# A change to a kernel

A Trainium2 kernel in Tile for eight cores. Each change is traced through the code before it is run; then its result is given, and at the end why.

## The inputs

From the reference program:

~~~python
D_MODEL = 1024
BATCH = 1
SEQ = 256
DEPTH = 2
GRID_W = 64
NA_HEADS = 8
NA_HEAD_DIM = 64
NA_WIDTH = NA_HEADS * NA_HEAD_DIM
NA_KR_MAX = 8
NA_KW = 16
HY_WIDTH = 512
HY_SHORT = 3
HY_POS_BANDS = 16
HY_POS_DIM = 1 + 2 * HY_POS_BANDS
HY_FFN_HIDDEN = 64
HY_DECAY_TARGET = 1e-2
HY_FAST_PCT = 0.3
HY_SLOW_PCT = 1.5
HY_FILTER_SCALE = 0.03
N_BRANCHES = 2
IN_WIDTH = 3 * NA_WIDTH + 3 * HY_WIDTH + N_BRANCHES * D_MODEL
PEER_HEADS = 8
PEER_NKEYS = 128
PEER_N = PEER_NKEYS * PEER_NKEYS
PEER_DKEY = 256
PEER_TOPK = 16
PEER_CHUNK = 128
EPS = 1e-6
kernel_name = "hybrid_na_hyena_peer_encoder"
_drawn_inputs = setup_float32
def setup_float32(seed: int = 0) -> dict:
    key = jax.random.key(0)
    ks = iter(jax.random.split(key, 32))
    def nrm(shape, scale):
        return jax.random.normal(next(ks), shape, jnp.float32) * scale
    return {
        "x": nrm((BATCH, SEQ, D_MODEL), 1.0),
        "norm1_g": 1.0 + nrm((DEPTH, D_MODEL), 0.02),
        "w_in": nrm((DEPTH, D_MODEL, IN_WIDTH), D_MODEL ** -0.5),
        "gate_b": nrm((DEPTH, N_BRANCHES, D_MODEL), 0.02),
        "na_q_g": 1.0 + nrm((DEPTH, NA_HEAD_DIM), 0.02),
        "na_k_g": 1.0 + nrm((DEPTH, NA_HEAD_DIM), 0.02),
        "na_rpb": nrm((DEPTH, NA_HEADS, 2 * NA_KR_MAX - 1, 2 * NA_KW - 1), 0.02),
        "hy_conv_w": nrm((DEPTH, HY_SHORT, 3 * HY_WIDTH), HY_SHORT ** -0.5),
        "hy_conv_b": nrm((DEPTH, 3 * HY_WIDTH), 0.02),
        "hy_w1": nrm((DEPTH, HY_POS_DIM, HY_FFN_HIDDEN), HY_POS_DIM ** -0.5),
        "hy_b1": nrm((DEPTH, HY_FFN_HIDDEN), 0.02),
        "hy_freq": 1.0 + nrm((DEPTH, HY_FFN_HIDDEN), 0.02),
        "hy_w2": nrm((DEPTH, HY_FFN_HIDDEN, HY_FFN_HIDDEN), HY_FFN_HIDDEN ** -0.5),
        "hy_b2": nrm((DEPTH, HY_FFN_HIDDEN), 0.02),
        "hy_w3": nrm((DEPTH, HY_FFN_HIDDEN, 2 * HY_WIDTH), HY_FILTER_SCALE * HY_FFN_HIDDEN ** -0.5),
        "hy_bias": nrm((DEPTH, HY_WIDTH), 1.0),
        "w_up_na": nrm((DEPTH, NA_WIDTH, D_MODEL), NA_WIDTH ** -0.5),
        "w_up_hy": nrm((DEPTH, HY_WIDTH, D_MODEL), HY_WIDTH ** -0.5),
        "w_out": nrm((DEPTH, D_MODEL, D_MODEL), D_MODEL ** -0.5),
        "norm2_g": 1.0 + nrm((DEPTH, D_MODEL), 0.02),
        "peer_wq": nrm((DEPTH, D_MODEL, PEER_HEADS * PEER_DKEY), D_MODEL ** -0.5),
        "peer_subkeys": nrm((DEPTH, PEER_HEADS, 2, PEER_NKEYS, PEER_DKEY // 2), (PEER_DKEY // 2) ** -0.5),
        "peer_u": nrm((DEPTH, PEER_N, D_MODEL), D_MODEL ** -0.5),
        "peer_v": nrm((DEPTH, PEER_N, D_MODEL), D_MODEL ** -0.5),
    }
def setup_float32(seed=0):
    import zlib
    import numpy as np
    out = dict(_drawn_inputs(seed))
    spreads = {}
    factors = {'gate_b': 8.0,
     'na_q_g': 8.0,
     'na_k_g': 8.0,
     'na_rpb': 8.0,
     'hy_b1': 8.0,
     'hy_freq': 8.0,
     'hy_b2': 8.0,
     'norm2_g': 8.0,
     'peer_wq': 2.918,
     'peer_subkeys': 2.918,
     'peer_u': 3.248,
     'peer_v': 2.905}
    for name, (base, spread) in spreads.items():
        noise = np.random.default_rng([zlib.crc32(name.encode()), seed]).standard_normal(out[name].shape)
        drawn = base * np.exp(spread * noise) if base else spread * noise
        out[name] = __import__('jax').numpy.asarray(drawn.astype(out[name].dtype))
    for name, factor in factors.items():
        out[name] = (out[name] * factor).astype(out[name].dtype)
    return out
def setup_inputs():
    return {k: jnp.asarray(v).astype(jnp.bfloat16) for k, v in setup_float32(0).items()}
~~~

## The kernel

This version passes the check below. Parts that the changes do not touch are left out, as marked.

~~~python
import math
import numpy as np
import concourse.bass as bass
from concourse import mybir
F32 = mybir.dt.float32
F16 = mybir.dt.float16
BF16 = mybir.dt.bfloat16
U16 = mybir.dt.uint16
AF = mybir.ActivationFunctionType
ALU = mybir.AluOpType
AX = mybir.AxisListType
GROUPS = [list(range(8))]
MESH = ("core_a", "core_b", "hbm")
EPS = 1e-6
NEG = -30000.0
# ... lines 16 to 29 left out
def host_constants():
# ... lines 31 to 33 left out
    fwd = np.zeros((256, 4, 128))
# ... lines 35 to 52 left out
    c["mask"] = np.tile(np.where(ok, 0.0, NEG), (2, 4)).astype(np.float16)
# ... lines 54 to 64 left out
    z = np.concatenate([tt, np.cos(fr * w), -np.sin(fr * w)], axis=-1).astype(np.float32)
# ... lines 66 to 69 left out
def kernel(tc, ins, outs):
    nc = tc.nc
    out = outs[0]
    V, S, P, T = nc.vector, nc.scalar, nc.gpsimd, nc.tensor
# ... lines 74 to 80 left out
    def allgather(dst, src):
        exchange(dst, src, "R p f -> S p R f", "repeat")
    def alltoall(dst, src):
        exchange(dst, src, "R p S f -> S p R f", "rearrange")
# ... lines 85 to 89 left out
    ):
        def psum(shape, dt, name, tag="mm"):
            return pp.tile(shape, dt, name=name, tag=tag, bufs={"mm": 4, "ax": 3, "gt": 1}[tag])
        bulk = []
        def load(dst, src, after=None, depth=3):
            b_ = nc.sync.dma_start(out=dst, in_=src)
            info = mybir.DependencyInfo(mybir.DependencyClass.Sync, mybir.DependencyReason.DATA)
            if len(bulk) >= depth:
                tc.add_manual_dep(b_.ins, bulk[-depth].ins.name, info, reason="few loads in flight")
            if after is not None:
                tc.add_manual_dep(b_.ins, after.ins.name, info, reason="keep the exchange ahead of the load")
# ... lines 101 to 103 left out
        manual.__enter__()
        xin = cp.tile([32, 1024], BF16, name="xin", tag="xio")
        nc.sync.dma_start(out=xin[:], in_=ins["x"][0])
# ... lines 107 to 113 stand in the diff
        idb = cp.tile([128, 128], BF16, name="idb")
        ones = cp.tile([128, 128], F32, name="ones")
        V.memset(ones[:], 1.0)
# ... lines 117 to 120 left out
        V.tensor_copy(idb[:], id16[:])
        V.tensor_copy(id32[:], id16[:])
        GRP = (1, 3, 0, 2, 4, 5)
        def load_win(l, after=None, depth=3):
            W = wp.tile([128, 8, 6, 64], BF16, name=f"win{l}", tag="win")
            Wg = wp.tile([128, 8, 2, 128], BF16, name=f"wg{l}", tag="wg")
            src = ins["w_in"][l].rearrange("(k p) n -> p k n", p=128)
# ... lines 128 to 130 left out
        def load_wg(l, Wg, after=None):
            src = ins["w_in"][l].rearrange("(k p) n -> p k n", p=128)
            for g in range(2):
                for kh in (slice(0, 4), slice(4, 8)):
                    load(Wg[:, kh, g, :], src[:, kh, bass.ds(pid * 128 + 3072 + 1024 * g, 128)], after)
        def const_load(k, shape, dt, eng=None):
            t_ = cp.tile(shape, dt, name="s_" + k)
            (eng or nc.sync).dma_start(out=t_[:], in_=cst[k][tuple(slice(None) for _ in shape)])
            return t_
        win = {0: load_win(0, None, 6)}
# ... lines 141 to 143 left out
        for r, k in ((R_B1, "hy_b1"), (R_FR, "hy_freq"), (R_B2, "hy_b2")):
            nc.gpsimd.dma_start(out=stgf[r : r + 1, :], in_=ins[k].rearrange("l c -> (l c)").unsqueeze(0))
# ... lines 146 to 148 left out
        nc.gpsimd.dma_start(out=hw1b[:], in_=ins["hy_w1"].rearrange("l a b -> a l b"))
# ... lines 150 to 153 left out
        for l in range(2):
            nc.sync.dma_start(out=hw2b[64 * l : 64 * l + 64, l, :], in_=ins["hy_w2"][l])
        for r, k in ((R_QG, "na_q_g"), (R_KG, "na_k_g")):
            nc.sync.dma_start(out=stg[r : r + 2, 0:64], in_=ins[k][:, :])
        cws = ins["hy_conv_w"].rearrange("l j (g c) -> (l j) g c", c=512)
        cbs = ins["hy_conv_b"].rearrange("l (g c) -> l g c", c=512)
# ... lines 160 to 173 left out
        def load_brev(l, after=None):
            brev = sp.tile([128, 2, 256], BF16, name=f"brev{l}", tag="brev")
# ... lines 176 to 179 left out
        def new_wup(l):
            return wp.tile([128, 2, 8, 128], BF16, name=f"wup{l}", tag="wup")
        def load_wup(l, na, b, after=None):
            nm = ("w_up_na", "w_up_hy")[b]
            for half in range(2):
                load(na[64 * half : 64 * half + 64, b], ins[nm][l].rearrange("(h p) d -> p h d", p=64), after)
        def load_wo(l, after=None):
# ... lines 187 to 190 left out
        def load_wq(l, after=None):
# ... lines 192 to 195 left out
            load(sk[:], ins["peer_subkeys"][l, 0].rearrange("a k d -> k a d"), after)
            return wq, sk
        def norm_gather(xT, row, name, fill=lambda n: None):
            sq = sp.tile([128, 8, 32], F32, name=f"sq{name}", tag="sq")
            sr = sp.tile([128, 2, 32], F32, name=f"sr{name}", tag="sr", bufs=2)
            xg = sp.tile([128, 8, 32], F32, name=f"xg{name}", tag="xg")
            gb = lambda k: g32[:, row + k : row + k + 4].unsqueeze(2).to_broadcast([128, 4, 32])
            for h in range(2):
                kh = slice(4 * h, 4 * h + 4)
                V.tensor_mul(sq[:, kh], xT[:, kh], xT[:, kh])
                V.tensor_reduce(sr[:, h, :], sq[:, kh].rearrange("p k t -> p t k"), axis=AX.X, op=ALU.add)
            fill(0)
            pss = psum([32, 1], F32, f"pss{name}")
            for h in range(2):
                T.matmul(pss[:], sr[:, h, :], ones[:, 0:1], start=(h == 0), stop=(h == 1))
            for h in range(2):
                V.tensor_mul(xg[:, 4 * h : 4 * h + 4], xT[:, 4 * h : 4 * h + 4], gb(4 * h))
# ... lines 213 to 217 left out
            V.tensor_scalar(dg[:], id32[0:32, 0:32], rs[:], None, op0=ALU.mult)
            fill(1)
            prs = psum([128, 32], F32, f"prs{name}")
            T.matmul(prs[:], ones[0:32, :], dg[:], start=True, stop=True)
            rb = prs[:].unsqueeze(1).to_broadcast([128, 8, 32])
            v3 = lambda a: a[:].rearrange("p (k t) -> p k t", k=8)
            hi = sp.tile([128, 256], F16, name=f"hi{name}", tag="hi")
            V.tensor_mul(v3(hi), xg[:], rb)
            hf_ = sp.tile([128, 256], F32, name=f"hf{name}", tag="hnf")
            V.tensor_mul(v3(hf_), xg[:], rb)
            lo = sp.tile([128, 256], F16, name=f"lo{name}", tag="lo")
            V.tensor_sub(lo[:], hf_[:], hi[:])
            return gather2(hi, lo, name)
        def gather2(hi, lo, name):
            Hs = [sp.tile([128, 8, 256], F16, name=f"{tg}{name}", tag=tg) for tg in ("Hh", "Hl")]
            with tc.collective(replica_groups=GROUPS, shared_outs=[Hs[0][:], Hs[1][:]], sems=2) as cc:
                incs = [
                    cc.remote_dma_broadcast_einops(H_[:], src[:], remote_sem=sm, repeat="R p f -> S p R f")
                    for H_, src, sm in zip(Hs, (hi, lo), cc.sems)
                ]
                for H_, sm, inc in zip(Hs, cc.sems, incs):
                    cc.wait_inc(sm, inc, acquire=[H_[:]])
            return [H_[:].rearrange("p r (k t) -> p r k t", k=8) for H_ in Hs]
        dum = cp.tile([128, 4], F32, name="dum")
# ... lines 242 to 249 stand in the diff
        V.tensor_scalar(xdg[:], id32[0:32, 0:32], xss[:], None, op0=ALU.mult)
        psa = psum([128, 36], BF16, "psa")
        T.transpose(psa[:], stga[:], idb[0:36, 0:36])
        g32 = cp.tile([128, 32], F32, name="g32")
        V.tensor_scalar_mul(g32[:], psa[:, 0:32], 32.0)
# ... lines 255 to 258 left out
        def rsin(dst, arg, name):
            kk = sp.tile([128, 256], F32, name=f"kk{name}", tag="e1")
            V.tensor_scalar(kk[:], arg, 1.0 / (2 * math.pi), MAGIC, op0=ALU.mult, op1=ALU.add)
            V.tensor_scalar(kk[:], kk[:], -MAGIC, None, op0=ALU.add)
            rr_ = sp.tile([128, 256], F32, name=f"rr{name}", tag="e0")
            V.scalar_tensor_tensor(rr_[:], kk[:], -2 * math.pi, arg, op0=ALU.mult, op1=ALU.add)
            V.tensor_scalar(rr_[:], rr_[:], 3.1415925, -3.1415925, op0=ALU.min, op1=ALU.max)
            S.activation(dst, rr_[:], AF.Sin)
        def filter_hidden():
            p1 = psum([128, 256], F32, "hp1")
            T.matmul(p1[:], hw1[:].rearrange("p l c -> p (l c)"), zpos[:], start=True, stop=True)
            a1 = sp.tile([128, 256], F32, name="a1", tag="m0")
            V.tensor_scalar(a1[:], p1[:], vecf[:, R_B1 : R_B1 + 1], vecf[:, R_FR : R_FR + 1], op0=ALU.add, op1=ALU.mult)
            h1 = sp.tile([128, 256], F32, name="h1", tag="m1")
            rsin(h1[:], a1[:], "a")
            yield
            p2 = psum([128, 256], F32, "hp2")
            T.matmul(p2[:], hw2[:], h1[:], start=True, stop=True)
            a2 = sp.tile([128, 256], F32, name="a2", tag="m0")
            V.tensor_scalar(a2[:], p2[:], vecf[:, R_B2 : R_B2 + 1], vecf[:, R_FR : R_FR + 1], op0=ALU.add, op1=ALU.mult)
            h2 = sp.tile([128, 256], F32, name="h2", tag="h2")
            rsin(h2[:], a2[:], "b")
# ... lines 281 to 329 stand in the diff
        S.activation(vecf[:, 0:3], pstf[:, 0:3], AF.Copy)
        hw1 = cp.tile([33, 2, 64], F32, name="hw1")
        S.activation(hw1[:], hw1b[:], AF.Copy)
        hw2 = cp.tile([128, 128], F32, name="hw2")
        S.activation(hw2[:], hw2b[:].rearrange("p l c -> p (l c)"), AF.Copy)
# ... lines 335 to 341 stand in the diff
        cA = cp.tile([128, 4, 2, 64], F32, name="cA")
        cB = cp.tile([128, 4, 2, 64], F32, name="cB")
        iota16 = cp.tile([128, 16], F16, name="iota16")
        P.iota(iota16[:], [[1, 16]], base=0, channel_multiplier=0, allow_small_or_imprecise_dtypes=True)
        irep = cp.tile([128, 128, 16], F16, name="irep")
        W, Wg = win[0]
        nxt = {}
        fwd = cp.tile([128, 2, 512], F32, name="fwd")
        for i in range(2):
            load(fwd[:, i], cst["fwd"][:, i], lo_op)
        hbias = cp.tile([128, 2, 64], BF16, name="hbias")
        load(hbias[:], ins["hy_bias"][:, :].unsqueeze(0).to_broadcast([128, 2, 64]), lo_op)
        flip = cp.tile([128, 128], F16, name="flip")
        load(flip[:], cst["flip"][:, :], lo_op)
        mask = cp.tile([128, 256], F16, name="mask")
        load(mask[:], cst["mask"][:, :], lo_op)
        load_wg(0, Wg, lo_op)
        brev = load_brev(0, lo_op)
# ... lines 360 to 362 left out
        wup = new_wup(0)
        load_wup(0, wup, 1, lo_op)
        load_wup(0, wup, 0, lo_op)
# ... lines 366 to 368 left out
        def load_u(l, after=None, q0=0, q1=16):
            un = []
            for q in range(q0, q1):
                u_ = wp.tile([128, 1024], BF16, name=f"un{l}_{q}", tag=f"uv{q}")
                load(u_[:], ins["peer_u"][l, 128 * q : 128 * q + 128, :], after)
# ... lines 374 to 376 left out
        def load_v(l, after=None, vt=(), q0=0, q1=16):
            vt = list(vt)
            for q in range(q0, q1):
                v_ = wp.tile([128, 1024], BF16, name=f"v{l}_{q}", tag=f"uv{q}")
                load(v_[:], ins["peer_v"][l].rearrange("(i j) d -> j i d", j=128)[:, q, :], after)
                vt.append(v_)
            return vt
        on_act = [False]
        def transpose_u(l, un, uT):
            for i in range(16):
                ptr = psum([128, 8, 128], BF16, f"ptr{l}_{i}", "ax")
                for k in range(8):
                    T.transpose(ptr[:, k, :], un[i][:, 128 * k : 128 * k + 128], idb[:])
                with tc.high_priority(-400):
                    if i % 2 == 0 and not on_act[0]:
                        V.tensor_copy(uT[:, i], ptr[:])
                    else:
                        S.activation(uT[:, i], ptr[:], AF.Copy)
                yield
        def take(gen, n=1):
            for _ in range(n):
                next(gen, None)
# ... lines 399 to 404 stand in the diff
                for g in range(3):
                    nl = nhl if g == 2 else 2
                    if hl >= nl:
                        continue
                    for k in range(8):
                        mm = T.matmul(
                            pj[g][:], W[:, k, 2 * g : 2 * g + 2, :].rearrange("p g f -> p (g f)"), H[hl][:, :, k, :],
                            start=(hl == 0 and k == 0), stop=(hl == nl - 1 and k == 7),
                        )
                        first.setdefault(hl, mm)
                if hl == 0 and l == 0:
                    pst = psum([128, 32], BF16, "pst", "ax")
                    T.transpose(pst[:], stg[:], idb[0:32, 0:32])
                    vec = cp.tile([128, 32], F32, name="vec")
                    S.activation(vec[:], pst[:], AF.Copy)
                    qkg = cp.tile([64, 2], F32, name="qkg")
                    V.scalar_tensor_tensor(
                        qkg[:], vec[0:64, R_QG : R_QG + 2], 8.0, vec[0:64, R_KG : R_KG + 2], op0=ALU.mult, op1=ALU.mult
                    )
                    take(filt)
            if l == 0:
                pass
            else:
                un = load_u(1, first[1])
# ... lines 429 to 436 stand in the diff
                take(utr, plan[p][1])
            pgt = psum([128, 2, 256], F32, f"pgt{l}", "gt")
            def gates():
                for b in range(2):
                    for m in range(8 * nhl):
                        T.matmul(
                            pgt[:, b, :], Wg[:, m % 8, b, :], H[m // 8][:, :, m % 8, :], start=(m == 0), stop=(m == 8 * nhl - 1)
                        )
# ... lines 445 to 457 stand in the diff
                u_ = sp.tile([128, 256], F32, name=f"u{l}_{g}", tag=f"e{g}")
                cw = lambda j: vec[lo_:128, R_CW + 6 * g + 3 * l + j : R_CW + 6 * g + 3 * l + j + 1]
                S.activation(
                    u_[lo_:128], pin[lo_:128], AF.Identity, bias=vec[lo_:128, R_CB + 2 * g + l : R_CB + 2 * g + l + 1], scale=cw(1)
                )
                V.scalar_tensor_tensor(u_[lo_:128, 1:256], pin[lo_:128, 0:255], cw(0), u_[lo_:128, 1:256], op0=ALU.mult, op1=ALU.add)
                V.scalar_tensor_tensor(u_[lo_:128, 0:255], pin[lo_:128, 1:256], cw(2), u_[lo_:128, 0:255], op0=ALU.mult, op1=ALU.add)
                cv[g] = u_
            mix = sp.tile([128, 4, 512], F32, name=f"mix{l}", tag="G")
            m2 = lambda n: mix[:, n, :].rearrange("p (i f) -> p i f", i=2)
            sqk, sc, pexp = m2(0)[0:64], m2(2), m2(3)
            for g in range(2):
                S.activation(sqk[:, g, :], pj[1 - g][0:64, :], AF.Square)
            conv(0)
            pcs = psum([128, 2, 2], F32, f"pcs{l}", "ax")
            for i in range(2):
                for g in range(2):
                    T.matmul(pcs[:, i, g : g + 1], sqk[:, g, 128 * i : 128 * i + 128], ones[0:64, 0:1], start=True, stop=True)
            rsk = sp.tile([128, 2, 2], F32, name=f"rsk{l}", tag="rsk", bufs=2)
# ... lines 477 to 483 stand in the diff
                T.transpose(pz[:, i, :], cv[0][:, 128 * i : 128 * i + 128], id32[:])
            x1t = sp.tile([128, 2, 64], F32, name=f"x1t{l}", tag="x1t")
            S.activation(x1t[:], pz[:, :, 0:64], AF.Copy)
            zn = sp.tile([128, 2, 64], F32, name=f"zn{l}", tag="zn")
            V.tensor_mul(zn[:], pz[:, :, 64:128], x1t[:])
            kT = sp.tile([64, 256], F32, name=f"kT{l}", tag="kT")
            V.tensor_scalar(kT[:], pj[0][0:64, :], qkg[:, l : l + 1], None, op0=ALU.mult)
            qT = sp.tile([64, 256], F32, name=f"qT{l}", tag="qT")
            S.activation(qT[:], pj[1][0:64, :], AF.Copy)
            dgk = sp.tile([128, 2, 128], F32, name=f"dgk{l}", tag="dgk")
            for i in range(2):
                V.tensor_scalar(dgk[:, i, :], id32[:], rsk[:, i, 1:2], None, op0=ALU.mult)
            fillers("b")
            prk = psum([64, 256], F32, f"prk{l}", "ax")
            for i in range(2):
                T.matmul(prk[:, 128 * i : 128 * i + 128], ones[:, 0:64], dgk[:, i, :], start=True, stop=True)
# ... lines 500 to 517 stand in the diff
            V.tensor_mul(y2[:], pf[:], cB[:, :, l, :])
            yy = mix[:, 1, :].rearrange("p (c a f) -> p c a f", c=4, a=2)
# ... lines 520 to 531 stand in the diff
            bo = sp.tile([128, 256], F32, name=f"bo{l}", tag="bo")
            V.tensor_mul(bo[:], py[:], x0d[:])
            bhl = sp.tile([128, 256], F16, name=f"bhl{l}", tag="bhl")
            S.activation(bhl[0:kp], bo[0:kp], AF.Copy)
            if l == 0:
# ... lines 537 to 566 stand in the diff
            ahl = sp.tile([128, 256], F16, name=f"ahl{l}", tag="ahl")
            S.activation(ahl[0:kp], pa[0:kp], AF.Copy)
            if l == 0:
                V.tensor_sub(ahl[64:128, :], pa[64:128, :], ahl[64:128, :])
            AA = sp.tile([128, 8, 256], F16, name=f"AA{l}", tag="Hc1")
            allgather(AA[0:kp], ahl[0:kp])
            pup = [psum([128, 256], F32, f"pup{l}_{b}") for b in range(2)]
            m0 = sp.tile([128, 256], F32, name=f"m0_{l}", tag="m0")
            m1 = sp.tile([128, 256], F32, name=f"m1_{l}", tag="m1")
            fillers("h")
            for b in range(2):
                S.activation(gt[:, b, :], pgt[:, b, :], AF.Tanh, bias=gbh[:, 2 * l + b : 2 * l + b + 1], scale=0.5)
            for h in range(8):
                T.matmul(pup[1][:], wup[0:kp, 1, h, :], BB[0:kp, h, :], start=(h == 0), stop=(h == 7))
            V.scalar_tensor_tensor(m1[:], gt[:, 1, :], 1.0, pup[1][:], op0=ALU.add, op1=ALU.mult)
            fillers("i")
            gate_u = None
            for h in range(8):
                mm = T.matmul(pup[0][:], wup[0:kp, 0, h, :], AA[0:kp, h, :], start=(h == 0), stop=(h == 7))
                gate_u = gate_u or mm
            if l == 0:
                wq, sk = load_wq(0, gate_u)
            V.scalar_tensor_tensor(m0[:], gt[:, 0, :], 1.0, pup[0][:], op0=ALU.add, op1=ALU.mult)
# ... lines 590 to 592 left out
            if l == 0:
                ms_ = sp.tile([128, 256], F32, name=f"ms_{l}", tag="bo")
                V.tensor_add(ms_[:], m0[:], m1[:])
                V.tensor_sub(mg[:, :, 1, :], r3(ms_), mg[:, :, 0, :])
# ... lines 597 to 602 stand in the diff
            for h in range(2):
                kh = slice(4 * h, 4 * h + 4)
                px = psum([128, 4, nhl, 32], F32, f"px{l}_{h}")
                for d in range(4):
                    c0 = 512 * h + 128 * d
                    for k in range(8):
                        mm = T.matmul(px[:, d].rearrange("p a t -> p (a t)"), wo[:, k, c0 : c0 + 128], MG[:, k, :], start=(k == 0), stop=(k == 7))
                        gate_u = gate_u or mm
                V.scalar_tensor_tensor(x1[:, kh], px[:, :, 0, :], 0.5, xT[:, kh], op0=ALU.mult, op1=ALU.add)
                if l == 0:
                    V.scalar_tensor_tensor(x1[:, kh], px[:, :, 1, :], 0.5, x1[:, kh], op0=ALU.mult, op1=ALU.add)
# ... lines 614 to 617 left out
            H2 = norm_gather(x1, R_N2 + 8 * l, f"n2_{l}", lambda n: fillers(f"n{n}"))
            on_act[0] = False
            take(utr, 16)
            pskt = psum([128, 2, 128], BF16, f"pskt{l}", "ax")
            for p_ in range(2):
                T.transpose(pskt[:, p_, :], sk[:, p_, :], idb[:])
# ... lines 624 to 627 left out
            def dense():
                for ii in range(8):
                    pA = psum([128, 2, 256], F32, f"pA{l}_{ii}", "ax")
# ... lines 631 to 633 left out
                    S.activation(
                        G[:, 2 * ii : 2 * ii + 2].rearrange("p i r t -> p (i r t)"), pA[:].rearrange("p i t -> p (i t)"), AF.Gelu_apprx_tanh
                    )
                    yield
            agen = dense()
            qp = sp.tile([128, 2, 2, 8, 16], F32, name=f"qp{l}", tag="qp", bufs=1)
            pq = [psum([128, 256], F32, f"pq{l}_{p_}") for p_ in range(2)]
            first = None
            for hl in range(2):
                for p_ in range(2):
                    for k in range(8):
                        mm = T.matmul(
                            pq[p_][:], wq[:, k, 128 * p_ : 128 * p_ + 128], H2[hl][:, :, k, :],
                            start=(hl == 0 and k == 0), stop=(hl == 1 and k == 7),
# ... lines 648 to 654 stand in the diff
                            S.activation(qp[:, p_], src, AF.Copy)
                        else:
                            V.tensor_copy(qp[:, p_], src)
            psn = []
            for i in range(2):
                ps_ = psum([128, 2, 128], F32, f"psn{l}_{i}", "gt" if i == 0 else "mm")
                for p_ in range(2):
                    T.matmul(ps_[:, p_, :], qp[:, p_, i].rearrange("p r t -> p (r t)"), skT[:, p_, :], start=True, stop=True)
                if i == 1:
                    sc1 = sp.tile([128, 2, 128], F32, name=f"sc1_{l}", tag="sqn")
                    S.activation(sc1[:], ps_[:], AF.Copy)
# ... lines 666 to 673 left out
            def topk(i, hold=None):
                n_ = f"{l}_{i}"
# ... lines 676 to 681 left out
                V.tensor_add(
                    cand[:], tv[:, 0, :].unsqueeze(2).to_broadcast([128, 16, 16]), tv[:, 1, :].unsqueeze(1).to_broadcast([128, 16, 16])
                )
                fv = sp.tile([128, 16], F32, name=f"fv{n_}", tag="fv", bufs=2)
                fi = sp.tile([128, 16], U16, name=f"fi{n_}", tag="fi", bufs=2)
                tmp2 = sp.tile([128, 256], F32, name=f"tmp2{n_}", tag="m0")
# ... lines 688 to 694 stand in the diff
                sh = V.tensor_scalar(ai[:, 0, :], fi[:], 4, None, op0=ALU.logical_shift_right)
                if i == 1:
                    tc.add_manual_dep(
                        sh.ins, last_oh[0].ins.name,
                        mybir.DependencyInfo(mybir.DependencyClass.NoSync, mybir.DependencyReason.DATA), reason="tile 0 first",
# ... lines 700 to 703 left out
                V.tensor_tensor(
                    eq[:].rearrange("p a k b -> p (a k) b"),
                    ai[:].rearrange("p a k -> p (a k)").unsqueeze(2).to_broadcast([128, 32, 16]),
                    iota16[:].unsqueeze(1).to_broadcast([128, 32, 16]), op=ALU.is_equal,
                )
                dn = sp.tile([128, 16], F32, name=f"dn{n_}", tag="dn", bufs=2)
                V.tensor_scalar(dn[:], th[:], -1.0, 1.0, op0=ALU.mult, op1=ALU.add)
                V.tensor_mul(eq[:], eq[:], ix[:].unsqueeze(2).to_broadcast([128, 2, 16, 16]))
                V.reciprocal(dn[:], dn[:])
                with nc.allow_low_precision(reason="sum of one nonzero integer below 128"):
                    V.tensor_reduce(pk[:, 0:2, :], eq[:], axis=AX.X, op=ALU.add)
                ev = sp.tile([128, 16], F32, name=f"ev{n_}", tag="ev", bufs=2)
                V.scalar_tensor_tensor(ev[:], th[:], 1.0, dn[:], op0=ALU.add, op1=ALU.mult)
                es = sp.tile([128, 1], F32, name=f"es{n_}", tag="es", bufs=2)
                V.tensor_reduce(es[:], ev[:], axis=AX.X, op=ALU.add)
                er = sp.tile([128, 1], F32, name=f"er{n_}", tag="er", bufs=2)
                V.reciprocal(er[:], es[:])
                V.tensor_scalar(pk[:, 2, :], ev[:], er[:], None, op0=ALU.mult)
                yield pk
            def send(i, pk):
                n_ = f"{l}_{i}"
                ppk = psum([16, 3, 128], F16, f"ppk{n_}")
                for c in range(3):
                    T.transpose(ppk[:, c, :], pk[:, c, :], id16[:])
# ... lines 728 to 731 left out
                return rk
            def onehots(i, rk):
                n_ = f"{l}_{i}"
# ... lines 735 to 750 stand in the diff
                ob = sp.tile([128, 128, 16], F16, name=f"ob{n_}", tag="Hc1")
                bc = lambda c: hk[:, c, :].unsqueeze(1).to_broadcast([128, 128, 16])
                V.tensor_tensor(ob[:], irep[:], bc(1), op=ALU.is_equal)
                V.tensor_tensor(oa[:], irep[:], bc(0), op=ALU.is_equal)
                last_oh[0] = V.tensor_tensor(oa[:], oa[:], bc(2), op=ALU.mult)
                return oa, ob
            def weights(i, oa, ob):
                n_ = f"{l}_{i}"
                ws = sp.tile([128, 128, 16], F16, name=f"ws{n_}", tag="ws")
                for q in range(4):
                    pw = psum([128, 4, 128], F32, f"pw{n_}_{q}")
                    for t_ in range(4):
                        T.matmul(pw[:, t_, :], ob[:, :, 4 * q + t_], oa[:, :, 4 * q + t_], start=True, stop=True)
                    if q % 2 == 0:
                        V.tensor_copy(ws[:, :, 4 * q : 4 * q + 4].rearrange("p i t -> p t i"), pw[:])
                    else:
                        S.activation(ws[:, :, 4 * q : 4 * q + 4].rearrange("p i t -> p t i"), pw[:], AF.Copy)
                WR = sp.tile([128, 8, 256], F16, name=f"WR{n_}", tag="Hl")
                alltoall(WR[:], ws[:].rearrange("p (s i) t -> p s (i t)", s=8))
                return WR
            xN = sp.tile([128, 8, 32], F32, name=f"x2_{l}", tag="xT")
            os_, OR = {}, {}
            def scale(i, WR):
# ... lines 774 to 778 left out
            def expert_out(i):
                n_ = f"{l}_{i}"
                tk = slice(16 * i, 16 * i + 16)
                os_ = sp.tile([128, 8, 8, 16], F16, name=f"os{n_}", tag="os", bufs=2)
                OR[i] = sp.tile([128, 8, 128], F16, name=f"OR{n_}", tag=("gt", "qp")[i])
                for dg_ in range(2):
                    po = psum([128, 4, 128], F32, f"po{n_}_{dg_}")
                    for d in range(4):
# ... lines 787 to 792 stand in the diff
                        yield
                    dst, src = os_[:, :, 4 * dg_ : 4 * dg_ + 4, :].rearrange("p r d t -> p d r t"), po[:].rearrange("p d (r t) -> p d r t", r=8)
                    if dg_ == 0:
                        V.tensor_copy(dst, src)
                    else:
                        S.activation(dst, src, AF.Copy)
                alltoall(OR[i][:], os_[:].rearrange("p r d t -> p r (d t)"))
                yield
            def combine(i):
                tk = slice(16 * i, 16 * i + 16)
                psm = psum([128, 128], F32, f"psm{l}_{i}", "ax")
                for r in range(8):
                    T.matmul(psm[:], id16[:], OR[i][:, r, :], start=(r == 0), stop=(r == 7))
                V.tensor_add(xN[:, :, tk], x1[:, :, tk], psm[:].rearrange("p (d t) -> p d t", d=8))
            last_oh = [None]
            top0, top1 = topk(0), topk(1)
            next(top0)
            pk0 = next(top0)
            next(top1)
            take(agen, 4)
            rk0 = send(0, pk0)
# ... lines 814 to 823 stand in the diff
            oh1 = onehots(1, rk1)
            take(out0, 3)
            WR1 = weights(1, *oh1)
            take(out0, 5)
            scale(1, WR1)
            out1 = expert_out(1)
            take(out1, 4)
            combine(0)
            take(out1, 5)
            combine(1)
            xT = xN
            if l == 0:
                (W, Wg), brev, wup, wo, (wq, sk) = nxt["win"], nxt["brev"], nxt["wup"], nxt["wo"], nxt["wq"]
                S.activation(dum[:, 3:4], xN[:, 0, 0:1], AF.Exp)
                H = norm_gather(xT, R_N1 + 8, "n1_1")
        xo = cp.tile([32, 1024], BF16, name="xo", tag="xio")
        for hh in range(2):
            pt = psum([32, 512], F32, f"pt{hh}")
            for k in range(4):
                T.transpose(pt[:, 128 * k : 128 * k + 128], xT[:, 4 * hh + k, :], id32[:])
# ... lines 844 to 848 left out
~~~

## The check

Each version is built for the chip and then run in the instruction-level simulator with its race detector on. The run must end, and the outputs must be finite and agree with the reference within bounds. A version can fail by a data race, a semaphore race, a deadlock, NaN or inf, wrong values, a read of memory that it has not written, or a refusal by the build. The simulator fills memory that was never written with NaN and refuses most reads of bytes that still belong to an earlier tile. Tile gives a tile its slot at its first write; tiles of one tag take their slots in the order in which the code first writes them, while other ready work may be reordered; a deadlock over slots is found when the kernel is built.

## Change 1, to the kernel above

~~~diff
--- before.py
+++ after.py
@@ -107,7 +107,7 @@
         id16 = cp.tile([128, 128], F16, name="id16")
         nc.scalar.dma_start(out=id16[:], in_=cst["id16"][:, :])
         stga = cp.tile([36, 128], BF16, name="stga")
-        nc.gpsimd.dma_start(out=stga[0:16, :], in_=ins["norm1_g"].rearrange("l (k p) -> (l k) p", p=128))
+        nc.sync.dma_start(out=stga[0:16, :], in_=ins["norm1_g"].rearrange("l (k p) -> (l k) p", p=128))
         nc.gpsimd.dma_start(out=stga[16:32, :], in_=ins["norm2_g"].rearrange("l (k p) -> (l k) p", p=128))
         nc.gpsimd.dma_start(out=stga[32:36, :], in_=ins["gate_b"].rearrange("l b p -> (l b) p"))
         id32 = cp.tile([128, 128], F32, name="id32")
@@ -242,8 +242,11 @@
         xjunk = sp.tile([32, 1024], BF16, name="xjunk", tag="gt")
         xss = cp.tile([32, 1], F32, name="xss")
         S.activation(xjunk[:], xin[:], AF.Square, accum_out=xss[:])
-        xf = sp.tile([32, 1024], F32, name="xf", tag="Hc0")
-        V.tensor_copy(xf[:], xin[:])
+        xT = sp.tile([128, 8, 32], F32, name="xT", tag="xT")
+        pxt = psum([128, 8, 32], BF16, "pxt")
+        for k in range(8):
+            T.transpose(pxt[:, k, :], xin[:, 128 * k : 128 * k + 128], idb[0:32, 0:32])
+        V.tensor_copy(xT[:], pxt[:])
         V.tensor_scalar_add(xss[:], xss[:], 1024.0 * EPS)
         P.tensor_tensor(xss[:], xss[:], mhalf[0:32, 0:1], op=ALU.pow)
         xdg = cp.tile([32, 32], F32, name="xdg")
@@ -281,49 +284,48 @@
             S.activation(dum[:, 1:2], h2[:, 0:1], AF.Exp)
             yield
             p3 = psum([128, 2, 256], F32, "hp3", "ax")
-            hf = sp.tile([128, 2, 4, 64], F32, name="hf", tag="gt")
+            hf = sp.tile([128, 2, 4, 64], F32, name="hf", tag="hfl")
             for i in range(2):
                 T.matmul(p3[:, i], h2[:, 128 * i : 128 * i + 128], hw3[:], start=True, stop=True)
                 V.tensor_mul(
                     hf[:, i], p3[:, i].rearrange("p (a c) -> p a c", c=64), decay[:, i].unsqueeze(1).to_broadcast([128, 4, 64])
                 )
             yield
-            gs = sp.tile([128, 4, 2, 2, 64], F32, name="gs", tag="ws")
-            for c in range(4):
-                pg = psum([128, 256], F32, f"pg{c}", "ax")
-                for i in range(2):
-                    T.matmul(
-                        pg[:], fwd[:, i, 128 * c : 128 * c + 128], hf[:, i].rearrange("p a c -> p (a c)"), start=(i == 0), stop=(i == 1)
-                    )
-                S.activation(gs[:, c].rearrange("p l s c -> p (l s c)"), pg[:], AF.Copy, scale=16.0)
-                if c == 1:
-                    yield
-            V.tensor_add(cA[:, 0:2], gs[:, 0:2, :, 0, :], gs[:, 0:2, :, 1, :])
-            V.tensor_add(cA[:, 0:2], cA[:, 0:2], hbias[:].unsqueeze(1).to_broadcast([128, 2, 2, 64]))
-            V.tensor_copy(cA[:, 2:4], cA[:, 0:2])
-            V.tensor_add(cA[0:1, 2], gs[0:1, 2, :, 0, :], gs[0:1, 2, :, 1, :])
-            V.tensor_add(cA[0:1, 2], cA[0:1, 2], hbias[0:1])
-            V.tensor_sub(cB[:, 0:2], gs[:, 2:4, :, 0, :], gs[:, 2:4, :, 1, :])
-            V.memset(cB[0:1, 0], 0.0)
-            V.tensor_copy(cB[:, 2:4], cB[:, 0:2])
-            yield
-        pxn = psum([128, 8, 32], F32, "pxn")
-        for k in range(8):
-            T.matmul(pxn[:, k, :], xf[:, 128 * k : 128 * k + 128], xdg[:], start=True, stop=True)
+            for l in range(2):
+                gs = sp.tile([128, 4, 2, 64], F32, name=f"gs{l}", tag="ws")
+                for c in range(4):
+                    pg = psum([128, 128], F32, f"pg{l}_{c}", "ax")
+                    for i in range(2):
+                        T.matmul(
+                            pg[:], fwd[:, i, 128 * c : 128 * c + 128], hf[:, i, 2 * l : 2 * l + 2].rearrange("p a c -> p (a c)"),
+                            start=(i == 0), stop=(i == 1),
+                        )
+                    S.activation(gs[:, c].rearrange("p s c -> p (s c)"), pg[:], AF.Copy, scale=16.0)
+                    if c == 1:
+                        yield
+                A, B = cA[:, :, l], cB[:, :, l]
+                V.tensor_add(A[:, 0:2], gs[:, 0:2, 0, :], gs[:, 0:2, 1, :])
+                V.tensor_add(A[:, 0:2], A[:, 0:2], hbias[:, l].unsqueeze(1).to_broadcast([128, 2, 64]))
+                V.tensor_copy(A[:, 2:4], A[:, 0:2])
+                V.tensor_add(A[0:1, 2], gs[0:1, 2, 0, :], gs[0:1, 2, 1, :])
+                V.tensor_add(A[0:1, 2], A[0:1, 2], hbias[0:1, l])
+                V.tensor_sub(B[:, 0:2], gs[:, 2:4, 0, :], gs[:, 2:4, 1, :])
+                V.memset(B[0:1, 0], 0.0)
+                V.tensor_copy(B[:, 2:4], B[:, 0:2])
+                yield
+        xg = sp.tile([128, 8, 32], F32, name="xg_x", tag="xg")
+        V.tensor_mul(xg[:], xT[:], g32[:, 0:8].unsqueeze(2).to_broadcast([128, 8, 32]))
+        pxr = psum([128, 32], F32, "pxr")
+        T.matmul(pxr[:], ones[0:32, :], xdg[:], start=True, stop=True)
         hi = sp.tile([128, 256], F16, name="hi_x", tag="hi")
         hf_ = sp.tile([128, 256], F32, name="hf_x", tag="hnf")
         lo = sp.tile([128, 256], F16, name="lo_x", tag="lo")
-        gx = g32[:, 0:8].unsqueeze(2).to_broadcast([128, 8, 32])
-        V.tensor_mul(hi[:].rearrange("p (k t) -> p k t", k=8), pxn[:], gx)
-        V.tensor_mul(hf_[:].rearrange("p (k t) -> p k t", k=8), pxn[:], gx)
+        rx = pxr[:].unsqueeze(1).to_broadcast([128, 8, 32])
+        V.tensor_mul(hi[:].rearrange("p (k t) -> p k t", k=8), xg[:], rx)
+        V.tensor_mul(hf_[:].rearrange("p (k t) -> p k t", k=8), xg[:], rx)
         lo_op = V.tensor_sub(lo[:], hf_[:], hi[:])
         H = gather2(hi, lo, "n1_0")
         S.activation(dum[0:32, 0:1], mhalf[0:32, 0:1], AF.Sin)
-        xT = sp.tile([128, 8, 32], F32, name="xT", tag="xT")
-        pxt = psum([128, 8, 32], BF16, "pxt")
-        for k in range(8):
-            T.transpose(pxt[:, k, :], xin[:, 128 * k : 128 * k + 128], idb[0:32, 0:32])
-        S.activation(xT[:], pxt[:], AF.Copy)
         pstf = psum([128, 4], BF16, "pstf", "ax")
         T.transpose(pstf[:, 0:3], stgf[:], idb[0:3, 0:3])
         vecf = cp.tile([128, 4], F32, name="vecf")
@@ -335,7 +337,6 @@
         hw3 = cp.tile([128, 256], F32, name="hw3")
         S.activation(hw3[:], hw3b[:].rearrange("p l s c -> p (l s c)"), AF.Copy)
         filt = filter_hidden()
-        next(filt)
         next(filt)
         iid = cp.tile([128, 2, 64], F32, name="iid")
         S.activation(iid[64:128], id32[64:128, 64:128].unsqueeze(1).to_broadcast([64, 2, 64]), AF.Copy)
@@ -399,6 +400,15 @@
         for l in range(2):
             nhl = 2 if l == 0 else 1
             kp = 64 * nhl
+            bm = sp.tile([128, 2, 256], F32, name=f"bm{l}", tag="bm")
+            def bias_mask():
+                pbm = psum([128, 2, 256], F32, f"pbm{l}", "ax")
+                for i in range(2):
+                    T.matmul(pbm[:, i, :], flip[:], brev[:, 1 - i, :], start=True, stop=False)
+                    T.matmul(pbm[:, i, :], id16[:], mask[:], start=False, stop=True)
+                S.activation(bm[:], pbm[:], AF.Copy)
+            if l == 1:
+                bias_mask()
             pj = [psum([128, 256], F32, f"pj{l}_{g}") for g in range(3)]
             first = {}
             for hl in range(2):
@@ -429,8 +439,8 @@
             uT = wp.tile([128, 16, 8, 128], BF16, name=f"uT{l}", tag="uT")
             utr = transpose_u(l, un, uT)
             plan = (
-                dict(a=(1, 0), b=(1, 0), c=(0, 0), d=(0, 0), e=(1, 0), f=(3, 0), g=(1, 1), h=(8, 1), i=(0, 2), j=(0, 3), n0=(0, 2), n1=(0, 1)),
-                dict(a=(1, 0), b=(1, 0), c=(0, 1), d=(0, 1), e=(2, 0), f=(0, 2), g=(0, 1), h=(0, 2), i=(0, 1), j=(0, 3), n0=(0, 2), n1=(0, 1)),
+                dict(a=(1, 0), b=(0, 0), c=(0, 0), e=(1, 0), f=(4, 0), g=(1, 1), h=(8, 1), i=(0, 2), j=(0, 3), n0=(0, 2), n1=(0, 1)),
+                dict(a=(1, 0), b=(1, 1), c=(0, 0), e=(1, 1), f=(1, 1), g=(0, 1), h=(0, 2), i=(0, 1), j=(0, 3), n0=(0, 2), n1=(0, 1)),
             )[l]
             def fillers(p):
                 take(gate_mm, plan[p][0])
@@ -445,13 +455,6 @@
                         if m % 4 == 3:
                             yield
             gate_mm = gates()
-            def bias_mask():
-                pbm = psum([128, 2, 256], F32, f"pbm{l}", "ax")
-                for i in range(2):
-                    T.matmul(pbm[:, i, :], flip[:], brev[:, 1 - i, :], start=True, stop=False)
-                    T.matmul(pbm[:, i, :], id16[:], mask[:], start=False, stop=True)
-                S.activation(bm[:], pbm[:], AF.Copy)
-            bm = sp.tile([128, 2, 256], F32, name=f"bm{l}", tag="bm")
             cv = {}
             def conv(g):
                 lo_, pin = (0, pj[2]) if g == 0 else (64, pj[0])
@@ -477,7 +480,7 @@
             V.tensor_scalar_add(rsk[:], pcs[:], 64.0 * EPS)
             P.tensor_tensor(rsk[:].rearrange("p i g -> p (i g)"), rsk[:].rearrange("p i g -> p (i g)"), mhalf[:, 0:4], op=ALU.pow)
             if l == 0:
-                take(filt)
+                take(filt, 2)
             fillers("a")
             pz = psum([128, 2, 128], F32, f"pz{l}")
             for i in range(2):
@@ -500,18 +503,19 @@
             V.tensor_mul(kT[:], kT[:], prk[:])
             fillers("c")
             if l == 0:
-                take(filt, 2)
+                take(filt)
+            vs = sp.tile([128, 256], F32, name=f"vs{l}", tag="vs")
+            S.activation(vs[64:128, :], pj[1][64:128, :], AF.Copy)
+            conv(1)
+            if l == 0:
+                bias_mask()
+            psc = psum([128, 2, 256], F32, f"psc{l}")
+            for i in range(2):
+                T.matmul(psc[:, i, :], qT[:, 128 * i : 128 * i + 128], kT[:], start=True, stop=True)
             pf = psum([128, 4, 64], F32, f"pf{l}")
             for c in range(4):
                 for i in range(2):
                     T.matmul(pf[:, c, :], fwd[:, i, 128 * c : 128 * c + 128], zn[:, i, :], start=(i == 0), stop=(i == 1))
-            vs = sp.tile([128, 256], F32, name=f"vs{l}", tag="vs")
-            S.activation(vs[64:128, :], pj[1][64:128, :], AF.Copy)
-            conv(1)
-            fillers("d")
-            psc = psum([128, 2, 256], F32, f"psc{l}")
-            for i in range(2):
-                T.matmul(psc[:, i, :], qT[:, 128 * i : 128 * i + 128], kT[:], start=True, stop=True)
             y1 = sp.tile([128, 4, 64], F32, name=f"y1_{l}", tag="y1")
             V.tensor_mul(y1[:], pf[:], cA[:, :, l, :])
             y2 = sp.tile([128, 4, 64], F32, name=f"y2_{l}", tag="y2")
@@ -520,12 +524,35 @@
             dup = lambda a: a.unsqueeze(2).to_broadcast([128, 2, 2, 64])
             V.tensor_sub(yy[:, 0:2], dup(y1[:, 0:2, :]), dup(y2[:, 2:4, :]))
             V.tensor_add(yy[:, 2:4], dup(y2[:, 0:2, :]), dup(y1[:, 2:4, :]))
-            bias_mask()
             fillers("e")
             pxd = psum([128, 256], F32, f"pxd{l}", "ax")
             T.matmul(pxd[:], iid[64:128].rearrange("p a f -> p (a f)"), cv[1][64:128, :], start=True, stop=True)
             x0d = sp.tile([128, 256], F32, name=f"x0d{l}", tag="x0d")
             S.activation(x0d[:], pxd[:], AF.Copy)
+            nmx = sp.tile([128, 2], F32, name=f"nmx{l}", tag="nmx")
+            ssum = sp.tile([128, 2], F32, name=f"ssum{l}", tag="ssum")
+            rsum = sp.tile([128, 2], F32, name=f"rsum{l}", tag="rsum")
+            for i in range(2):
+                V.scalar_tensor_tensor(sc[:, i, :], psc[:, i, :], rsk[:, i, 0:1], bm[:, i, :], op0=ALU.mult, op1=ALU.add)
+                V.tensor_reduce(nmx[:, i : i + 1], sc[:, i, :], axis=AX.X, op=ALU.max, negate=True)
+                S.activation(pexp[:, i, :], sc[:, i, :], AF.Exp, bias=nmx[:, i : i + 1], accum_out=ssum[:, i : i + 1])
+                V.reciprocal(rsum[:, i : i + 1], ssum[:, i : i + 1])
+                V.tensor_scalar(pexp[:, i, :], pexp[:, i, :], rsum[:, i : i + 1], None, op0=ALU.mult)
+            pvt = psum([128, 2, 64], F32, f"pvt{l}", "ax")
+            for i in range(2):
+                T.transpose(pvt[:, i, :], vs[64:128, 128 * i : 128 * i + 128], id32[64:128, 64:128])
+            vv = sp.tile([128, 2, 2, 64], F32, name=f"vv{l}", tag="vv")
+            S.activation(vv[:], pvt[:].unsqueeze(2).to_broadcast([128, 2, 2, 64]), AF.Copy)
+            fillers("f")
+            gt = sp.tile([128, 2, 256], F32, name=f"gt{l}", tag="gt")
+            ppt = psum([128, 2, 256], F32, f"ppt{l}")
+            for i in range(2):
+                for kt in range(2):
+                    T.transpose(ppt[:, kt, 128 * i : 128 * i + 128], pexp[:, i, 128 * kt : 128 * kt + 128], id32[:])
+            pT = sc
+            V.tensor_copy(pT[:, 0, :], ppt[:, 0, :])
+            S.activation(pT[:, 1, :], ppt[:, 1, :], AF.Copy)
+            fillers("g")
             py = psum([128, 256], F32, f"py{l}")
             for c in range(4):
                 T.matmul(py[:], yy[:, c].rearrange("p a f -> p (a f)"), inv[:, c, :], start=(c == 0), stop=(c == 3))
@@ -537,30 +564,6 @@
                 V.tensor_sub(bhl[64:128, :], bo[64:128, :], bhl[64:128, :])
             BB = sp.tile([128, 8, 256], F16, name=f"BB{l}", tag="Hc0")
             allgather(BB[0:kp], bhl[0:kp])
-            nmx = sp.tile([128, 2], F32, name=f"nmx{l}", tag="nmx")
-            ssum = sp.tile([128, 2], F32, name=f"ssum{l}", tag="ssum")
-            rsum = sp.tile([128, 2], F32, name=f"rsum{l}", tag="rsum")
-            for i in range(2):
-                V.scalar_tensor_tensor(sc[:, i, :], psc[:, i, :], rsk[:, i, 0:1], bm[:, i, :], op0=ALU.mult, op1=ALU.add)
-                V.tensor_reduce(nmx[:, i : i + 1], sc[:, i, :], axis=AX.X, op=ALU.max, negate=True)
-                S.activation(pexp[:, i, :], sc[:, i, :], AF.Exp, bias=nmx[:, i : i + 1], accum_out=ssum[:, i : i + 1])
-                V.reciprocal(rsum[:, i : i + 1], ssum[:, i : i + 1])
-                V.tensor_scalar(pexp[:, i, :], pexp[:, i, :], rsum[:, i : i + 1], None, op0=ALU.mult)
-            pvt = psum([128, 2, 64], F32, f"pvt{l}", "ax")
-            for i in range(2):
-                T.transpose(pvt[:, i, :], vs[64:128, 128 * i : 128 * i + 128], id32[64:128, 64:128])
-            vv = sp.tile([128, 2, 2, 64], F32, name=f"vv{l}", tag="vv")
-            S.activation(vv[:], pvt[:].unsqueeze(2).to_broadcast([128, 2, 2, 64]), AF.Copy)
-            fillers("f")
-            gt = sp.tile([128, 2, 256], F32, name=f"gt{l}", tag="gt")
-            ppt = psum([128, 2, 256], F32, f"ppt{l}")
-            for i in range(2):
-                for kt in range(2):
-                    T.transpose(ppt[:, kt, 128 * i : 128 * i + 128], pexp[:, i, 128 * kt : 128 * kt + 128], id32[:])
-            pT = sc
-            V.tensor_copy(pT[:, 0, :], ppt[:, 0, :])
-            S.activation(pT[:, 1, :], ppt[:, 1, :], AF.Copy)
-            fillers("g")
             pa = psum([128, 256], F32, f"pa{l}")
             for kt in range(2):
                 T.matmul(pa[:], vv[:, kt].rearrange("p a f -> p (a f)"), pT[:, kt, :], start=(kt == 0), stop=(kt == 1))
@@ -597,6 +600,8 @@
             MG = sp.tile([128, 8, 32 * nhl], F16, name=f"MG{l}", tag="MG")
             alltoall(MG[:], mg[:].rearrange("p r a t -> p r (a t)"))
             S.activation(dum[:, 2:3], m0[:, 0:1], AF.Gelu_apprx_tanh)
+            if l == 0:
+                take(filt, 2)
             fillers("j")
             x1 = sp.tile([128, 8, 32], F32, name=f"x1_{l}", tag="x1")
             gate_u = None
@@ -648,7 +653,7 @@
                         )
                         if first is None:
                             first = mm
-                            vt = load_v(l, first, (), 0, 12)
+                            vt = load_v(l, first)
                     if hl == 1:
                         src = pq[p_][:].rearrange("p (r i t) -> p i r t", r=8, i=2)
                         if p_ == 0:
@@ -688,7 +693,12 @@
                 top16(fv[:], fi[:], cand[:].rearrange("p a b -> p (a b)"), tmp2[:])
                 yield
                 nm = sp.tile([128, 1], F32, name=f"nm{n_}", tag="nm", bufs=2)
-                V.tensor_scalar(nm[:], fv[:, 0:1], -0.5, None, op0=ALU.mult)
+                sh = V.tensor_scalar(nm[:], fv[:, 0:1], -0.5, None, op0=ALU.mult)
+                if i == 1:
+                    tc.add_manual_dep(
+                        sh.ins, last_oh[0].ins.name,
+                        mybir.DependencyInfo(mybir.DependencyClass.NoSync, mybir.DependencyReason.DATA), reason="tile 0 first",
+                    )
                 th = sp.tile([128, 16], F32, name=f"th{n_}", tag="th", bufs=2)
                 S.activation(th[:], fv[:], AF.Tanh, bias=nm[:], scale=0.5)
                 ai = sp.tile([128, 2, 16], U16, name=f"ai{n_}", tag="ai", bufs=2)
@@ -735,16 +745,9 @@
                 phk = psum([128, 3, 16], F32, f"phk{n_}")
                 for h in range(8):
                     mm = T.matmul(phk[:].rearrange("p c t -> p (c t)"), sel[:, h, :], rk[:, h, :], start=(h == 0), stop=(h == 7))
-                if i == 0:
-                    vt.extend(load_v(l, mm, (), 12, 16))
                 if l == 0 and i == 0:
                     nxt["win"] = load_win(1, mm)
                     nxt["brev"] = load_brev(1, mm)
-                    nxt["wup"] = new_wup(1)
-                    load_wup(1, nxt["wup"], 1, mm)
-                elif l == 0:
-                    load_wg(1, nxt["win"][1], mm)
-                    load_wup(1, nxt["wup"], 0, mm)
                 hk = sp.tile([128, 3, 16], F16, name=f"hk{n_}", tag="hk", bufs=2)
                 V.tensor_copy(hk[:], phk[:])
                 oa = sp.tile([128, 128, 16], F16, name=f"oa{n_}", tag="Hc0")
@@ -787,6 +790,11 @@
                         c0 = 512 * dg_ + 128 * d
                         for e in range(16):
                             mm = T.matmul(po[:, d, :], vt[e][:, c0 : c0 + 128], Pm[:, e, :, tk], start=(e == 0), stop=(e == 15))
+                        if l == 0 and i == 0 and dg_ == 0 and d == 0:
+                            load_wg(1, nxt["win"][1], mm)
+                            nxt["wup"] = new_wup(1)
+                            load_wup(1, nxt["wup"], 1, mm)
+                            load_wup(1, nxt["wup"], 0, mm)
                         if l == 0 and i == 1 and dg_ == 0 and d == 0:
                             nxt["wo"] = load_wo(1, mm)
                             nxt["wq"] = load_wq(1, mm)
@@ -814,10 +822,10 @@
             take(agen, 1)
             oh0 = onehots(0, rk0)
             pk1 = next(top1)
+            take(agen, 2)
+            WR0 = weights(0, *oh0)
             take(agen, 1)
-            WR0 = weights(0, *oh0)
             rk1 = send(1, pk1)
-            take(agen, 2)
             scale(0, WR0)
             out0 = expert_out(0)
             take(out0, 1)
~~~

### Trace

1. The diff in order, with what each hunk touches:
 - `stga[0:16]` load: moves from the gpsimd queue to sync.
 - Head: `xf` (tag Hc0) goes. `xT`/`pxt` (mm) move up, and the copy goes from Scalar to Vector.
 - `filter_hidden`: `hf` takes the new tag "hfl". `gs` is split per layer (tag ws, `pg{l}_{c}` in ax). `pxn` becomes `xg` times `pxr`. One `next(filt)` goes.
 - `bm`/`bias_mask`: defined at the loop top; called there for l=1 and after `conv(1)` for l=0.
 - `plan`: key d dropped, counts changed.
 - `take(filt)` counts change in three places.
 - `psc` comes before `pf`. The softmax block moves ahead of `py`, `BB`.
 - `load_v` loads all 16 at once.
 - `nm` of tile 1 gets a NoSync edge.
 - wg/wup loads for layer 1 move into `expert_out(0)`.
 - Dense takes and `weights(0)`, `send(1)` are reordered.

2. Load of `stga`. Rows 0:16, 16:32 and 32:36 are disjoint, and `T.transpose(psa[:], stga[:], ...)` reads all 36. All three writers remain, and Tile tracks a DMA on either queue. Closed.

3. Head arithmetic. Is `idb` written before the moved transposes? `V.tensor_copy(idb[:], id16[:])` stands above them. Each transpose turns [32,128] into [128,32] bf16; the Trainium skill says a 2-byte transpose fills whole words when runs are even and start on 4 bytes, and 32 columns at 64-byte offsets satisfy that. `pxt` is 512 B, one bank. Vector reads bf16 PSUM and writes fp32 SBUF, which is legal.
 `pxr` is `ones[0:32,:]` transposed times the diagonal `xdg`, so out[p,t] = xdg[t,t], the inverse norm of token t on all partitions. Old: x·r·g with g32 = 32·g; new: (x·g)·r. These agree up to rounding. `V.tensor_mul(hi.., xg[:], rx)` has one SBUF and one PSUM input, within the skill's limit of one PSUM tensor input.
 `xg_x` is [128,8,32] F32, the same as the other tiles of tag xg, and it is dead after `hf_`. `xT` is first read by `norm_gather` or `x1` much later. Closed.

4. The generator, counted by hand. Its yields: Y1 after h1, Y2 after the Exp on dum, Y3 after `hf`, Y4 after c=1 of layer 0, Y5 after `B` of layer 0, Y6 after c=1 of layer 1, Y7 at the end. The takes: `next(filt)` gives Y1; `take(filt)` by `qkg` gives Y2; `take(filt, 2)` after `rsk` gives Y3, Y4; `take(filt)` after filler c gives Y5; `take(filt, 2)` after the MG exchange gives Y6, Y7.
 Does `y1` of layer 0 read `cA[:, :, 0]` after Y5? The Y5 take stands above `pf` and `y1`. Layer 1 reads after Y7. Both halves are written first.
 The generator's `l` is its own loop variable, so the outer `l` does not disturb it. `cA`, `fwd`, `hbias` are bound before the first trip that names them.

5. Values in `gs`. `hf[:, i, 2*l : 2*l+2]` takes 2 of 4 blocks of 64; the old layout `(l s c)` put layer l at exactly those. `pg` is [128,128], and `gs[:, c]` is [128,2,64], 128 elements. `A = cA[:, :, l]` is [128,4,64], so `A[0:1, 2]` is [1,64], matching `gs[0:1, 2, 0, :]` and `hbias[0:1, l]`. The row-0 rewrite follows the copy, as in the old code, and `B[0:1, 0]` is zeroed before `B[:, 2:4]` is copied. Same coefficients.

6. Does anything held longer block a shared slot? `hf` now lives from Y3 to Y7, while the tile `gt` (tag gt) is written at filler h. Under the old tag this would have met `gt` before Y7's reader was issued; under "hfl" nothing else uses the tag. Added space is 4·2·64·4 = 2048 B per buffer; the pool total cannot be formed from the printed lines, and the growth is small.
 `gs1` follows `gs0` in tag ws, and `gs0`'s last reader is issued at Y5, before `gs1`'s first write. The later `ws0` follows Y7. Closed.

7. The second filter stage now runs with three `pj` tiles open. Tag mm has 4 banks: `pj0`, `pj1`, `pj2`, then `hp2`. Earlier mm tiles (`pxt`, `psa`, `pxr`, `hp1`) all have issued readers. `hp2` is freed by `a2`, which depends only on `hp2` and `vecf`. `pz` comes next and can take that bank or `pj2`'s after `conv(0)`. Its temporaries e1, e0, m0 are finished before the convolutions write e0 and e1. No cycle.

8. Banks through attention. `psc` comes after `kT`, `qT`, `vs`, `conv(1)`, readers of `pj0` and `pj1`, all issued above it. Then `pf`, `ppt`, `py`, `pa` come in that order. `pf` ends at `y2`, `psc` at `sc`, `ppt` at the two `pT` copies, each before or independent of the next tile. At most four are open. In ax: `pcs`, `hp3`, pairs of `pg`, `prk`, `pbm`, `pxd`, `pvt`, `ptr` each have a reader right behind the writes. No tile waits for a reader that stands behind a later tile of its tag.

9. Mix rows. `sqk` uses row 0, `yy` row 1, `sc` row 2, `pexp` row 3. `py` now reads `yy` after the softmax has written rows 2 and 3; row 1 is untouched. `pT = sc` overwrites row 2 after `pexp` has been computed from it. Closed.

10. `bm`. For l=0 the call precedes `sc`. For l=1 it precedes `pj`, and `brev` was rebound from `nxt["brev"]` at the end of layer 0. In `pbm` each i is start then stop before the next i starts, so the second `first_mm` clears only bits of a finished group.

11. Fillers. Calls left: a, b, c, e, f, g, h, i, j, n0, n1; every one is a key. Gates for l=0 yield 8 times; takes up to h are 1+1+4+1+8 = 15. For l=1 there are 4 yields, and a, b, e, f give 4; the fourth comes after b=1, m=7. `pgt` is complete before the Tanh. Transposes finish with `take(utr, 16)`.

12. Exchanges. BB precedes AA on every core as before, on tags Hc0 and Hc1. `xf` leaving Hc0 makes BB its first user, just as AA is the first of Hc1. The body of `exchange` is left out. The order WR0 then `rk1` is also unchanged.

13. Expert loads. `load_v(l, first)` gives 16 tiles over uv0..uv15; the `un` readers were issued by `take(utr, 16)`. `vt[e]` reaches e=15. For layer 1, `nxt["win"]` is set in `onehots(0)`, before `expert_out(0)` at dg_=0, d=0 reads it; `nxt["wup"]` is set there and unpacked later. Its matmul needs only v loads earlier in the sync chain, so the depth-3 dependences have no cycle.

14. Dense: 4+1+2+1 = 8 trips before `scale(0)`, all of G. The new edge on `nm` uses `last_oh[0]`; top1's first `next` stops at the yield before `nm`, and its second comes after `onehots(0)` has set it. Both ends are Vector instructions, in that program order. No None, no cycle.

15. Weighing. The riskiest new access is the layer-1 half of `cA`/`cB`, delayed beyond MG with `hf` alive across `gt`; `tag="hfl"` and the second `take(filt, 2)` close it. Next is the `hp2` bank beside three `pj`, closed by `a2`. No printed line yields a failure; the remaining doubt is the unformed space total and the hidden exchange. The forecast is a pass.

Verdict before the run: it passes the check (chance of passing: 86 in 100).

### Result

The version passed the check.

## Why change 1 passed

A near version read memory that it had not written, or went out of bounds:

~~~text
concourse.bass_interp.WorkerFailure: Worker process crashed during simulation: 1 (exit code 1), 2 (exit code 1), 3 (exit code 1), 4 (exit code 1), 5 (exit code 1), 6 (exit code 1), 7 (exit code 1), 8 (exit code 1)
Worker 1 raised RuntimeError: Attempt to read data for sbuf tensor cA_229 (id: 44) accessed memory that's uninitialized
(The other workers' errors are in this exception's `raised`, and on stderr.)
~~~

From that version to this one:

~~~diff
--- before.py
+++ after.py
@@ -481,5 +481,5 @@
             P.tensor_tensor(rsk[:].rearrange("p i g -> p (i g)"), rsk[:].rearrange("p i g -> p (i g)"), mhalf[:, 0:4], op=ALU.pow)
             if l == 0:
-                take(filt)
+                take(filt, 2)
             fillers("a")
             pz = psum([128, 2, 128], F32, f"pz{l}")
~~~

The riskiest place is the hand-counted coroutine `filt`. `filter_hidden` now has seven yields, and layer 0's half of `cA` and `cB` is written only between the fourth (`if c == 1`) and the fifth. The first consumer is `V.tensor_mul(y1[:], pf[:], cA[:, :, l, :])`. The advances before it are `next(filt)`, the take by `qkg`, `take(filt, 2)` after `rsk`, and the take after filler c: 1+1+2+1 = 5. The two after the MG exchange bring the total to 7, which also writes layer 1's half before its own loop trip.

The near version differs only in `take(filt)` at `rsk`. It stands at the fourth yield when `y1` is written out, so no instruction earlier in the program fills `cA[:, :, 0]`. Its run stopped on `cA_229`, "accessed memory that's uninitialized". The message names the tensor, not the reader; in the printed code that first `y1` product is the earliest read of `cA` with no write issued before it. By count its last two takes would reach only yield 6, leaving layer 1's sums unissued too (not run).

The rule comes from the code and the message: Tile orders a read only behind writes already issued, and a generator issues nothing until advanced.

On a chip. No chip run of this version is shown, and a pass in the simulator leaves that open.

The trace in hindsight. Step 4 decided it: its seven yields and takes of 1, 1, 2, 1, 2 recount correctly.

Step 3 is false in "`xT` is first read by `norm_gather` or `x1` much later": `V.tensor_mul(xg[:], xT[:], ...)` reads it in the head. It is harmless, since `V.tensor_copy(xT[:], pxt[:])` is issued earlier and writes it all.

Step 13 is false in "needs only v loads": the matmul also reads `Pm[:, e, :, tk]`, whose writes are on omitted lines (`scale` is the likely place).

Step 6 left the space total open and step 12 the body of `exchange`, both on omitted lines. The pass settles both for the build and the simulator.

To carry over. When a change adds yields to a generator that is advanced by counted `take` calls, number its yields and sum the takes before every read of what it writes, for each layer separately.
